# A change to a kernel

A Trainium2 kernel in raw Bass. Each change is traced through the code before it is run; then its result is given, and at the end why.

## The inputs

From the reference program:

~~~python
D_MODEL = 1024
BATCH = 1
SEQ = 256
DEPTH = 2
N_MIXERS = 2
CONV_WIDTH = 3
MLA_HEADS = 8
Q_LORA = 384
KV_LORA = 256
QK_NOPE = 128
QK_ROPE = 64
QK_HEAD = QK_NOPE + QK_ROPE
V_HEAD = 128
ROPE_THETA = 10000.0
ATTN_BLOCK = 128
PEER_HEADS = 8
PEER_KEYS = 128
PEER_EXPERTS = PEER_KEYS * PEER_KEYS
PEER_DKEY = 256
PEER_HALF = PEER_DKEY // 2
PEER_TOPK = 16
PEER_CHUNK = 128
NORM_EPS = 1e-6
kernel_name = "hybrid_shortconv_mla_peer_adaln"
_drawn_inputs = setup_inputs
def setup_inputs(seed: int = 0) -> dict:
    key = jax.random.key(seed)
    ks = jax.random.split(key, 24)
    f32 = jnp.float32
    n_conv = (DEPTH + N_MIXERS - 1) // N_MIXERS
    n_mla = DEPTH // N_MIXERS
    D = D_MODEL
    def nrm(k, shape, std):
        return jax.random.normal(k, shape, f32) * std
    def gain(k, shape):
        return 1.0 + 0.02 * jax.random.normal(k, shape, f32)
    x = jax.random.normal(ks[0], (BATCH, SEQ, D), f32)
    c = jax.random.normal(ks[1], (BATCH, D), f32)
    positions = jnp.broadcast_to(jnp.arange(SEQ, dtype=jnp.int32)[None, :], (BATCH, SEQ))
    return {
        "x": x,
        "c": c,
        "positions": positions,
        "tok_norm": gain(ks[2], (DEPTH, D)),
        "ch_norm": gain(ks[3], (DEPTH, D)),
        "ada_w": nrm(ks[4], (DEPTH, D, 6 * D), 0.5 * D ** -0.5),
        "ada_b": nrm(ks[5], (DEPTH, 6 * D), 0.02),
        "conv_in_w": nrm(ks[6], (n_conv, D, 3 * D), D ** -0.5),
        "conv_w": nrm(ks[7], (n_conv, CONV_WIDTH, D), CONV_WIDTH ** -0.5),
        "conv_out_w": nrm(ks[8], (n_conv, D, D), D ** -0.5),
        "mla_in_w": nrm(ks[9], (n_mla, D, Q_LORA + KV_LORA + QK_ROPE), D ** -0.5),
        "q_a_norm": gain(ks[10], (n_mla, Q_LORA)),
        "kv_a_norm": gain(ks[11], (n_mla, KV_LORA)),
        "q_b_w": nrm(ks[12], (n_mla, Q_LORA, MLA_HEADS * QK_HEAD), Q_LORA ** -0.5),
        "kv_b_w": nrm(ks[13], (n_mla, KV_LORA, MLA_HEADS * (QK_NOPE + V_HEAD)), KV_LORA ** -0.5),
        "q_norm": gain(ks[14], (n_mla, QK_HEAD)),
        "k_norm": gain(ks[15], (n_mla, QK_HEAD)),
        "mla_out_w": nrm(ks[16], (n_mla, MLA_HEADS * V_HEAD, D), (MLA_HEADS * V_HEAD) ** -0.5),
        "peer_q_w": nrm(ks[17], (DEPTH, D, PEER_HEADS * PEER_DKEY), D ** -0.5),
        "peer_subkeys": nrm(ks[18], (DEPTH, PEER_HEADS, 2, PEER_KEYS, PEER_HALF), PEER_HALF ** -0.5),
        "peer_u": nrm(ks[19], (DEPTH, PEER_EXPERTS, D), D ** -0.5),
        "peer_v": nrm(ks[20], (DEPTH, PEER_EXPERTS, D), 0.5),
    }
def setup_inputs(seed=0):
    import zlib
    import numpy as np
    out = dict(_drawn_inputs(seed))
    spreads = {}
    factors = {'tok_norm': 3.017,
     'ch_norm': 19.67,
     'q_a_norm': 8.0,
     'kv_a_norm': 8.0,
     'q_norm': 8.0,
     'k_norm': 8.0}
    for name, (base, spread) in spreads.items():
        noise = np.random.default_rng([zlib.crc32(name.encode()), seed]).standard_normal(out[name].shape)
        drawn = base * np.exp(spread * noise) if base else spread * noise
        out[name] = __import__('jax').numpy.asarray(drawn.astype(out[name].dtype))
    for name, factor in factors.items():
        out[name] = (out[name] * factor).astype(out[name].dtype)
    return out
~~~

## The kernel

This version passes the check below. Parts that the changes do not touch are left out, as marked.

~~~python
from contextlib import ExitStack
import numpy as np
import concourse.bass as bass
from concourse import mybir
F32 = mybir.dt.float32
F32R = mybir.dt.float32r
BF16 = mybir.dt.bfloat16
F16 = mybir.dt.float16
U32 = mybir.dt.uint32
I32 = mybir.dt.int32
ALU = mybir.AluOpType
ACT = mybir.ActivationFunctionType
AX = mybir.AxisListType
P = 128
D = 1024
KB = D // P
T = 256
TT = T // P
HEADS = 8
Q_LORA, KV_LORA, ROPE, NOPE, VH = 384, 256, 64, 128, 128
HALF_ROPE = ROPE // 2
QB, KVB = Q_LORA // P, KV_LORA // P
KEYS, TOPK = 128, 16
PAIRS = 2 * HEADS
SEL = HEADS * TOPK
# ... lines 26 to 32 stand in the diff
GROUPS = T // GT
G_SCALE = 2.0 ** 14
NEG = -3.0e38
C_ID, C_ONE, C_MASK, C_ROW, C_IOTA, C_ROWCOL, C_FREQ = 0, 128, 256, 640, 1152, 1168, 1172
C_N = 1176
V_TOK, V_CH, V_ADAB, V_CONV, V_QA, V_KVA, V_QN, V_KN = 0, 16, 32, 128, 152, 155, 157, 160
V_N = 164
STAGES = [("conv_in", 24), ("conv_out", 8), ("sel0", 32), ("ahead0", 16), ("mix0", 192), ("last0", 32),
# ... lines 41 to 43 left out
for _name, _count in [("conv_in", 24), ("conv_out", 8), ("peer_q0", 16), ("mla_in", 7), ("q_b", 6), ("k_b", 4),
# ... lines 45 to 56 left out
def program(nc, xT_in, c_in, pos_in, vec_in, con_in, ada_in, pan_in, key_in, iota_in, u_in, v_in, out):
    ctx = ExitStack()
    with ctx:
        def sb(name, shape, dt=F32):
            return ctx.enter_context(nc.sbuf_tensor(name, shape, dt))
        def sem(name):
            return ctx.enter_context(nc.semaphore(name))
        xT = sb("xT", [P, KB * T])
        con = sb("con", [P, C_N])
        vec = sb("vec", [P, V_N])
# ... lines 67 to 80 stand in the diff
        ia_t = sb("ia_t", [P, T], BF16)
        ib_t = sb("ib_t", [P, T], BF16)
        g32_t = sb("g32_t", [P, T])
        gh_t = sb("gh_t", [P, T], F16)
        gl_t = sb("gl_t", [P, T], F16)
        hot_b = sb("hot_b", [P, 2, KEYS * GT], BF16)
        hot_a = sb("hot_a", [P, 2, QUART * GT], BF16)
        hot_gh = sb("hot_gh", [P, 2, QUART * GT], F16)
        hot_gl = sb("hot_gl", [P, 2, QUART * GT], F16)
        w32 = sb("w32", [P, 2 * T])
        wt_hi = sb("wt_hi", [P, 2, 2 * T], F32R)
        wt_lo = sb("wt_lo", [P, 2, 2 * T], F32R)
        zero = sb("zero", [P, P], F32R)
# ... lines 94 to 101 left out
        top_i = ring_g[:, 5632:6144].bitcast(U32).rearrange("p (t n) -> p t n", t=TT)
        best_v = ring_g[:, 6144:6400].rearrange("p (t n) -> p t n", t=TT)
        best_p = ring_g[:, 6400:6656].bitcast(U32).rearrange("p (t n) -> p t n", t=TT)
        gate = ring_g[:, 6656:6912].rearrange("p (t n) -> p t n", t=TT)
        topi = ring_g[:, 6912:6976].bitcast(U32)
        bestp = ring_g[:, 6976:7008].bitcast(U32)
        dec_u = ring_g[:, 7040:7296].bitcast(U32).rearrange("p (x n) -> p x n", x=2)
# ... lines 109 to 114 stand in the diff
        conv_t = arena[:, 3072:3072 + T]
        qn = arena[:, 0:2048]
        qr = arena[:, 2048:3072]
        kn = arena[:, 3072:5120]
        kr = arena[:, 5120:6144]
        vv = arena[:, 6144:8192]
        sqn = arena[:, 8192:10240]
        sqr = arena[:, 10240:11264]
        rot = arena[:, 11264:12288]
        qz = arena[:, 12288:16384]
        kraw = act32[:, 0:512]
        lat = act32[:, 512:512 + 5 * T]
        smax = sb("smax", [P, 2, 2])
        ssum = sb("ssum", [P, 2, 2])
        topv = arena[:, 0:TT * 2 * TOPK]
        work = arena[:, 256:256 + TT * P]
        cand = arena[:, 512:512 + TT * 256]
        cwork = arena[:, 1024:1024 + TT * 256]
        bestv = arena[:, 1536:1536 + TT * TOPK]
# ... lines 134 to 140 left out
        ps = [ctx.enter_context(nc.psum_tensor(f"bank{b}", [P, 512], F32)) for b in range(8)]
        PAN = ps[0:2]
        STAT = ps[2]
        SC = ps[3:5]
# ... lines 145 to 156 left out
        hi_done = sem("panel_hi_ready")
        lo_done = sem("panel_lo_ready")
        pan_done = sem("panel_multiplied")
# ... lines 160 to 165 stand in the diff
        sum_ready = sem("square_sums_ready")
        rms_ready = sem("rms_ready")
        f32_ready = sem("activations_f32_ready")
        act_hi_ready = sem("activations_hi_ready")
        act_ready = sem("activations_split")
        sc_done = sem("key_scores_ready")
        sc_used = sem("key_scores_used")
        sc_seen = sem("key_scores_seen")
# ... lines 174 to 177 left out
        hot_ready = sem("one_hots_ready")
# ... lines 179 to 208 left out
        block = ctx.enter_context(nc.Block())
# ... lines 210 to 213 left out
        @block.sync
        def _(sp):
            def load(src, index, stage, j, unroll=0, it=0, width=D):
                slot, _, _, n = ring(stage, j, unroll, it)
                sp.wait_ge(lo_done, n)
                sp.dma_start(raw[:, slot, 0:width], src[bass.ds(index, 1), :, 0:width].rearrange("o p n -> p (o n)")
# ... lines 220 to 229 stand in the diff
                    for p in range(2):
                        load(pan_in, it * 2 + (DENSE[f"peer_q{l}"] + p), f"sel{l}", 2 * p, 4, it)
                        load(u_in, it * 2 + (k0 + p), f"sel{l}", 2 * p + 1, 4, it)
                with sp.Fori(0, 4) as it:
                    for j in range(4):
                        load(u_in, it * 4 + (k0 + 16 + j), f"ahead{l}", j, 4, it)
                for q in range(3):
                    with sp.Fori(0, 8) as it:
                        for e in range(4):
# ... lines 239 to 246 stand in the diff
            sp.dma_start(crow[:], c_in.partition_broadcast(P)).then_inc(s_const, 16)
            sp.dma_start(vec[:], vec_in).then_inc(s_const, 16)
# ... lines 249 to 266 stand in the diff
                load_panel("mla_in", j)
            sp.wait_ge(x_ready, 2)
            sp.dma_start(posi, pos_in.partition_broadcast(P)).then_inc(s_pos, 16)
            for j in range(RAW, 7):
                load_panel("mla_in", j)
            for j in range(6):
                load_panel("q_b", j, width=2 * Q_LORA)
            for j in range(4):
                load_panel("k_b", j, width=2 * KV_LORA)
            for j in range(2):
                load_panel("v_b", j)
            with sp.Fori(0, 2) as it:
                for j in range(4):
                    load_panel("mla_out", j, 4, it)
            sp.wait_ge(act_ready, 6)
            sp.dma_start(keys, key_in[1]).then_inc(s_key, 16)
            load_experts(1)
            sp.wait_ge(x_ready, 4)
            sp.dma_start(out, xT[:]).then_inc(s_out, 16)
            sp.wait_ge(s_out, 16)
        @block.tensor
        def _(pe):
# ... lines 289 to 296 left out
            def wait_panel(stage, j, unroll=0, it=0):
                _, half, _, n = ring(stage, j, unroll, it)
# ... lines 299 to 301 left out
            def full_panel(stage, j, unroll=0, it=0):
                half = wait_panel(stage, j, unroll, it)
                product(PAN[j % 2][:, 0:T], half, 0, KB, 0).then_inc(pan_done, 1)
# ... lines 305 to 309 left out
            def wait_split(stage, j, unroll, it):
                _, half, _, n = ring(stage, j, unroll, it)
                pe.wait_ge(lo_done, n + RAW)
                return half
            def u_panel(l, stage, j, unroll, it, nth, bank):
                half = wait_split(stage, j, unroll, it)
                pe.wait_ge(pan_read[l], nth)
                product(bank[:, 0:T], half, 0, KB, 0).then_inc(pan_done, 1)
            def v_panel(stage, j, unroll, it, par, e):
                half = wait_split(stage, j, unroll, it)
# ... lines 320 to 327 left out
            def scatter(l, par, count):
                pe.wait_ge(hot_ready, count)
                pe.wait_ge(g_read, count)
# ... lines 331 to 337 left out
            def peer(l):
# ... lines 339 to 341 left out
                with pe.Fori(0, 8) as it:
                    for p in range(2):
# ... lines 344 to 346 left out
                        pe.wait_ge(sc_used, it * 2 + (16 * l + p + 1))
# ... lines 348 to 350 left out
                        mm.then_inc(sc_done, 1)
                for t in range(TT):
                    pe.wait_ge(dec_done, TT * l + t + 1)
                    for n, src in enumerate((eab[:, (2 * t) * SEL:(2 * t + 1) * SEL],
                                             eab[:, (2 * t + 1) * SEL:(2 * t + 2) * SEL], gate[:, t, :])):
                        mm = pe.transpose(GB[t][:, n * P:(n + 1) * P], src, ident)
                    mm.then_inc(idx_done, 1)
                with pe.Fori(0, 4) as it:
                    for j in range(4):
                        scatter(l, j % 2, it * 4 + (64 * l + j + 1))
                        u_panel(l, f"ahead{l}", j, 4, it, it * 4 + (33 + j), PAN[j % 2])
                for n in range(4):
                    pe.matmul(YB[n][:], zero[:], act_hi[:, 0:512], start=True, stop=False, skip_group_check=True)
                for q in range(3):
                    with pe.Fori(0, 8) as it:
                        for s in range(2):
                            j = 64 * q + 4 * s
# ... lines 368 to 375 stand in the diff
                        pe.wait_ge(wt_ready, it * 2 + (64 * l + 48 + s + 1))
                        v_panel(f"last{l}", 2 * s, 4, it, s, 0)
                        v_panel(f"last{l}", 2 * s + 1, 4, it, s, 1)
                pe.wait_ge(y_copied, l + 1)
                for t in range(TT):
                    for g in range(2):
                        if 2 * t + g >= 2:
                            pe.wait_ge(yt_added, 4 * l + 2 * t + g - 1)
                        for k in range(4):
                            o = t * D + (4 * g + k) * P
# ... lines 386 to 388 left out
            def attention():
# ... lines 390 to 401 left out
                for j in range(6):
                    half = wait_panel("q_b", j)
                    product(PAN[j % 2][:, 0:T], half, 0, QB, 0)
                    product(PAN[j % 2][:, T:2 * T], half, Q_LORA, QB, 0).then_inc(pan_done, 1)
                for j in range(4):
                    half = wait_panel("k_b", j)
                    product(PAN[j % 2][:, 0:T], half, 0, KVB, QB)
                    product(PAN[j % 2][:, T:2 * T], half, KV_LORA, KVB, QB).then_inc(pan_done, 1)
# ... lines 410 to 419 left out
                for i in range(8):
# ... lines 421 to 423 left out
                    for e in range(2):
# ... lines 425 to 427 left out
                        for x in range(2):
                            row = (h % 4) if i < 4 else 0
# ... lines 430 to 472 left out
            pe.sem_inc(pan_done, 2)
            pe.sem_inc(g_done, 2)
# ... lines 475 to 488 left out
        def _(act):
            def split_hi(stage, j, unroll=0, it=0, width=D):
                slot, half, count, n = ring(stage, j, unroll, it)
                act.wait_ge(landed[slot], count)
                act.wait_ge(pan_done, n)
                nc.scalar.copy(w_hi[:, half, 0:width], raw[:, slot, 0:width]).then_inc(hi_done, 1)
            def split_act(n, src, width):
                act.wait_ge(f32_ready, n)
                nc.scalar.copy(act_hi[:, 0:width], src).then_inc(act_hi_ready, 1)
# ... lines 498 to 504 left out
            def gelu(l, stage, j, unroll, it, bank, slot):
                act.wait_ge(pan_done, ring(stage, j, unroll, it)[3] + 2)
                nc.scalar.activation(ring_g[:, bass.ds(slot * T, T)], bank[:, 0:T], ACT.Gelu).then_inc(pan_read[l], 1)
            def copy_gates(quarter, par, count, token0):
                act.wait_ge(g_done, count + 2)
# ... lines 510 to 512 left out
            def split_weighted(par, count):
                act.wait_ge(w_mul, count)
                nc.scalar.copy(wt_hi[:, par, :], w32[:]).then_inc(wt_hi_ready, 1)
            def peer(l):
                normalise(2 * l + 2)
                split_act([3, 7][l], act32, KB * T)
                act.sem_inc(pan_read[l], 2)
                with act.Fori(0, 8) as it:
                    for p in range(2):
                        split_hi(f"sel{l}", 2 * p + 1, 4, it)
                        act.wait_ge(pan_done, ring(f"sel{l}", 2 * p, 4, it)[3] + 2)
                        nc.scalar.copy(q_sb[:, p, :], PAN[0][:, 0:T]).then_inc(pan_read[l], 1)
                        split_hi(f"sel{l}", 2 * p + 2, 4, it)
                        gelu(l, f"sel{l}", 2 * p + 1, 4, it, PAN[1], it * 2 + p)
                act.wait_ge(gate_in, l + 1)
                nc.scalar.activation(gate, gate, ACT.Exp).then_inc(gate_exp, 1)
                with act.Fori(0, 4) as it:
                    for j in range(4):
# ... lines 531 to 557 stand in the diff
                i.then_inc(y_copied, 1)
            act.sem_inc(g_read, 2)
            act.wait_ge(s_const, 80)
            nc.scalar.activation(crow[:], crow[:], ACT.Silu).then_inc(s_silu, 1)
            split_hi("conv_in", 0)
# ... lines 563 to 565 left out
            with act.Fori(0, 2) as it:
                for j in range(12):
                    split_hi("conv_in", j + 1, 12, it)
            split_act(2, act32, KB * T)
            with act.Fori(0, 2) as it:
# ... lines 571 to 596 left out
            for i in range(8):
# ... lines 598 to 605 left out
                nc.scalar.activation(rms[:], (OV, STAT)[i % 2][:], ACT.Sqrt, bias=eps[:], scale=1.0 / QK_HEAD
                                     ).then_inc(head_rms, 1)
            for i in range(HEADS + 1):
                if i < HEADS:
                    act.wait_ge(s_masked, i + 1)
                    for t, (c0, c1) in enumerate(((0, P), (P, 3 * P))):
                        e = nc.scalar.activation(s_sb[:, i % 2, c0:c1], s_sb[:, i % 2, c0:c1], ACT.Exp,
                                                 bias=smax[:, i % 2, t:t + 1], scale=float(QK_HEAD) ** -0.5,
                                                 accum_out=ssum[:, i % 2, t:t + 1])
                    e.then_inc(p_exp, 1)
                if i >= 1:
                    act.wait_ge(p_tr, i)
                    nc.scalar.copy(pT[:, (i - 1) % 2, :], TR[(i - 1) % 2][:, 0:384]).then_inc(p_copied, 1)
            split_act(6, act32, KB * T)
            with act.Fori(0, 2) as it:
# ... lines 621 to 626 stand in the diff
                slot, half, _, n = ring(stage, j, unroll, it)
                dve.wait_ge(hi_done, n)
                dve.tensor_tensor(w_lo[:, half, 0:width], raw[:, slot, 0:width], w_hi[:, half, 0:width].bitcast(F32),
                                  ALU.subtract).then_inc(lo_done, 1)
            def split_act(n, src, width):
                dve.wait_ge(act_hi_ready, n)
                dve.tensor_tensor(act_lo[:, 0:width], src, act_hi[:, 0:width].bitcast(F32), ALU.subtract
                                  ).then_inc(act_ready, 1)
            def wait_product(stage, j, unroll=0, it=0):
# ... lines 636 to 651 stand in the diff
                                         op0=ALU.add, op1=ALU.mult)
                dve.wait_ge(rms_ready, n)
                dve.reciprocal(rstd[:, 0:T], rms[:, 0:T])
                dve.drain()
                dve.tensor_tensor(act32.rearrange("p (k t) -> p k t", t=T), xT[:].rearrange("p (k t) -> p k t", t=T),
                                  rstd[:, 0:T].unsqueeze(1).broadcast_to([P, KB, T]), ALU.mult)
                dve.drain()
                for k in range(KB):
                    i = dve.tensor_scalar(act32[:, k * T:(k + 1) * T], act32[:, k * T:(k + 1) * T], gain[:, k:k + 1],
                                          mod[:, sh + k:sh + k + 1], ALU.mult, ALU.add)
                i.then_inc(f32_ready, 1)
            def add_to_x(stage, l, last_count):
                dve.sem_inc(evac[stage], 2)
                with dve.Fori(0, 2) as it:
                    for j in range(4):
                        split_lo(stage, j + 1, 4, it)
                        wait_product(stage, j, 4, it)
                        xk = xT[:, bass.ds((it * 4 + j) * T, T)]
                        dve.scalar_tensor_tensor(out=xk, in0=PAN[j % 2][:, 0:T],
                                                 scalar=mod[:, bass.ds(it * 4 + (j + mod_col(l, 2)), 1)], in1=xk,
# ... lines 672 to 678 stand in the diff
                for t in range(TT):
                    dve.max_index(idx[t][:, 0:8], vals[t][:, 0:8], src[t])
                for t in range(TT):
# ... lines 682 to 687 stand in the diff
                dve.drain()
                for t in range(TT):
                    dve.max_index(idx[t][:, 8:16], vals[t][:, 8:16], spare[t])
            def select(l):
# ... lines 692 to 721 stand in the diff
                                  ).then_inc(gate_in, 1)
                for t in tiles:
                    dve.tensor_scalar(dec_u[:, 0, :], best_p[:, t, :], 4, None, ALU.logical_shift_right)
                    dve.tensor_scalar(dec_u[:, 1, :], best_p[:, t, :], 15, None, ALU.bitwise_and)
                    dve.tensor_copy(tif, top_i[:, t, :])
                    dve.drain()
                    dve.tensor_copy(dec_f, dec_u.rearrange("p x n -> p (x n)"))
                    for x in range(2):
                        dve.drain()
                        e4 = eq.rearrange("p (h k j) -> p h k j", h=HEADS, k=TOPK)
                        place = dec_f[:, x * SEL:(x + 1) * SEL].rearrange("p (h k) -> p h k", k=TOPK)
                        dve.tensor_tensor(e4, place.unsqueeze(3).broadcast_to([P, HEADS, TOPK, TOPK]),
                                          con[:, C_IOTA:C_IOTA + TOPK].unsqueeze(1).unsqueeze(1)
                                          .broadcast_to([P, HEADS, TOPK, TOPK]), ALU.is_equal)
                        dve.drain()
                        key = tif.rearrange("p (h x j) -> p h x j", h=HEADS, x=2)[:, :, x, :]
                        dve.tensor_tensor(e4, e4, key.unsqueeze(2).broadcast_to([P, HEADS, TOPK, TOPK]), ALU.mult)
# ... lines 739 to 741 left out
                    if t == 0:
                        dve.wait_ge(gate_exp, l + 1)
                        dve.tensor_reduce(esum, hk(gate), AX.X, ALU.add)
# ... lines 745 to 747 left out
                        dve.tensor_tensor(hk(gate), hk(gate), esum.unsqueeze(2).broadcast_to([P, TT * HEADS, TOPK]),
                                          ALU.mult)
                    dve.drain()
                    dve.sem_inc(dec_done, 1)
                for t in tiles:
                    dve.wait_ge(idx_done, TT * l + t + 1)
                    c = slice(t * P, (t + 1) * P)
                    dve.tensor_copy(ia_t[:, c], GB[t][:, 0:P])
                    dve.tensor_copy(ib_t[:, c], GB[t][:, P:2 * P])
                    dve.tensor_scalar(g32_t[:, c], GB[t][:, 2 * P:3 * P], G_SCALE, None, ALU.mult)
                dve.drain()
                dve.tensor_copy(gh_t[:], g32_t[:])
# ... lines 760 to 776 stand in the diff
                dve.tensor_tensor(w32[:], ring_g[:, bass.ds(slot * T, 2 * T)], arena[:, bass.ds(key * T, 2 * T)],
                                  ALU.mult).then_inc(w_mul, 1)
            def split_weighted(par, count):
                dve.wait_ge(wt_hi_ready, count)
                dve.tensor_tensor(wt_lo[:, par, :], w32[:], wt_hi[:, par, :].bitcast(F32), ALU.subtract
                                  ).then_inc(wt_ready, 1)
# ... lines 783 to 814 stand in the diff
                        for k in range(4):
                            kk = 4 * g + k
                            xk = xT[:, kk * T + t * P:kk * T + (t + 1) * P]
                            c = mod_col(l, 5) + kk
                            i = dve.scalar_tensor_tensor(out=xk, in0=GB[g][:, k * P:(k + 1) * P],
                                                         scalar=mod[:, c:c + 1], in1=xk, op0=ALU.mult, op1=ALU.add)
                        i.then_inc(yt_added, 1)
                dve.drain()
                dve.sem_inc(x_ready, 1)
# ... lines 824 to 828 left out
            def reduced(out_ap, shift):
                dve.tensor_scalar(tmp, ang, 1.0 / TWO_PI, shift / TWO_PI, ALU.mult, ALU.add)
# ... lines 831 to 835 left out
                src = ang
                for part in (PI_1, PI_2, PI_3):
                    dve.scalar_tensor_tensor(out=out_ap, in0=tmp, scalar=-part, in1=src, op0=ALU.mult, op1=ALU.add)
                    dve.drain()
                    src = out_ap
# ... lines 841 to 856 left out
            def attention():
# ... lines 858 to 867 left out
                dve.sem_inc(evac["mla_in"], 2)
# ... lines 869 to 875 left out
                dve.sem_inc(lat_in, 1)
# ... lines 877 to 887 left out
                dve.sem_inc(evac["q_b"], 2)
                for j in range(6):
                    split_lo("q_b", j + 1, width=2 * Q_LORA if j < 5 else 2 * KV_LORA)
                    wait_product("q_b", j)
                    dve.tensor_copy(arena[:, j * 2 * T:(j + 1) * 2 * T], PAN[j % 2][:]).then_inc(evac["q_b"], 1)
                dve.sem_inc(evac["k_b"], 2)
                for j in range(4):
                    split_lo("k_b", j + 1, width=2 * KV_LORA if j < 3 else D)
                    wait_product("k_b", j)
                    dve.tensor_copy(kn[:, j * 2 * T:(j + 1) * 2 * T], PAN[j % 2][:]).then_inc(evac["k_b"], 1)
# ... lines 898 to 904 left out
                for i in range(8):
# ... lines 906 to 908 left out
                    for e in range(2):
# ... lines 910 to 915 left out
                        for x in range(2):
                            c = slice((2 * x + h // 4) * T, (2 * x + h // 4 + 1) * T)
                            src = qr[r, c] if i < 4 else kraw[r, x * T:(x + 1) * T]
# ... lines 919 to 922 left out
                    if i == 3:
                        rotate(qr)
                        for h in range(HEADS):
                            z = qz[:, 2 * h * T:(2 * h + 2) * T].rearrange("p (x t) -> p x t", t=T)
                            src = rot.rearrange("p (x i t) -> p x i t", x=2, t=T)[:, :, h // 4, :]
# ... lines 928 to 931 left out
                dve.sem_inc(qk_ready, 1)
                for i in range(HEADS + 2):
# ... lines 934 to 943 left out
                    if 1 <= i <= HEADS:
# ... lines 945 to 948 left out
                        for t, (c0, c1) in enumerate(((0, P), (P, 3 * P))):
                            n = dve.tensor_scalar(s_sb[:, h % 2, c0:c1], s_sb[:, h % 2, c0:c1],
                                                  ssum[:, h % 2, t:t + 1], None, ALU.mult)
# ... lines 952 to 957 left out
                dve.sem_inc(f32_ready, 1)
                split_act(6, act32, KB * T)
                add_to_x("mla_out", 1, 3)
            dve.memset(eps[:], EPS)
            dve.memset(zero[:].bitcast(F32), 0.0)
# ... lines 963 to 973 stand in the diff
            dve.sem_inc(evac["conv_in"], 2)
            with dve.Fori(0, 2) as it:
                for b in range(4):
                    split_lo("conv_in", 3 * b + 1, 12, it)
                    wait_product("conv_in", 3 * b, 12, it)
                    dve.tensor_copy(c_sb, PAN[3 * b % 2][:, 0:T]).then_inc(evac["conv_in"], 1)
                    split_lo("conv_in", 3 * b + 2, 12, it)
                    dve.drain()
# ... lines 982 to 990 stand in the diff
                        dve.drain()
                        dve.scalar_tensor_tensor(out=conv_t, in0=u_pad[:, i:i + T], scalar=tap(i), in1=conv_t,
                                                 op0=ALU.mult, op1=ALU.add)
                    dve.drain()
# ... lines 995 to 1001 stand in the diff
            peer(0)
            attention()
            peer(1)
def shape_constants():
# ... lines 1006 to 1014 left out
    con[:, C_IOTA:C_IOTA + TOPK] = np.arange(TOPK)
# ... lines 1016 to 1018 left out
def kernel(x, c, positions, tok_norm, ch_norm, ada_w, ada_b, conv_in_w, conv_w, conv_out_w,
# ... lines 1020 to 1028 left out
    def packed(p, per):
        n, _, w = p.shape
# ... lines 1031 to 1039 left out
    conv_in = np.stack([ci[KB:2 * KB], ci[2 * KB:3 * KB], ci[0:KB]], 1).reshape(3 * KB, P, D)
# ... lines 1041 to 1052 left out
    vec = np.concatenate(
        [cols(tok_norm), cols(ch_norm), cols(ada_b), cols(conv_w[0]), cols(q_a_norm), cols(kv_a_norm),
         cols(q_norm[0][0:NOPE])] + ropes(q_norm[0]) + [cols(k_norm[0][0:NOPE])] + ropes(k_norm[0]), 1)
    vec = np.pad(vec, ((0, 0), (0, V_N - vec.shape[1])))
# ... lines 1057 to 1076 left out
~~~

## The check

Each version is built for the chip and then run in the instruction-level simulator with its race detector on. The run must end, and the outputs must be finite and agree with the reference within bounds. A version can fail by a data race, a semaphore race, a deadlock, NaN or inf, wrong values, a read of memory that it has not written, or a refusal by the build. The simulator fills memory that was never written with NaN and refuses most reads of bytes that still belong to an earlier tile.

## Change 1, to the kernel above

~~~diff
--- before.py
+++ after.py
@@ -26,7 +26,7 @@
 EPS = 1e-6
 QK_HEAD = NOPE + ROPE
 RAW = 4
-ADA = 2
+ADA = 8
 QUART = KEYS // 4
 AHEAD = QUART
 GT = 16
@@ -67,14 +67,14 @@
         eps = sb("eps", [P, 1])
         crow = sb("crow", [P, D])
         mod = sb("mod", [P, 96])
-        ada_sum = sb("ada_sum", [P, ADA])
+        ada_sum = sb("ada_sum", [P, 4])
         gain = sb("gain", [P, KB])
         raw = sb("raw", [P, RAW, D])
         w_hi = sb("w_hi", [P, 2, D], F32R)
         w_lo = sb("w_lo", [P, 2, D], F32R)
         act_hi = sb("act_hi", [P, KB * T], F32R)
         act_lo = sb("act_lo", [P, KB * T], F32R)
-        ada = sb("ada", [P, ADA, D])
+        ada1 = sb("ada1", [P, D])
         arena = sb("arena", [P, 2 * QUART * T])
         ring_g = sb("ring_g", [P, AHEAD * T])
         iota_x = sb("iota_x", [P, KEYS * GT], BF16)
@@ -109,6 +109,7 @@
         ang = ring_g[:, 7296:7552]
         tmp = ring_g[:, 7552:7808]
         posi = ring_g[:, 7808:8064].bitcast(I32)
+        ada = arena[:, 8192:8192 + ADA * D].rearrange("p (a d) -> p a d", d=D)
         sq = arena[:, 0:2048]
         c_sb = arena[:, 2048:2048 + T]
         u_pad = arena[:, 2560:2560 + T + 2]
@@ -160,6 +161,9 @@
         evac = {n: sem(f"evacuated_{n}") for n, _ in STAGES}
         ada_landed = [sem(f"ada_landed{i}") for i in range(ADA)]
         ada_used = sem("ada_rows_used")
+        ada1_landed = sem("ada1_landed")
+        ada1_used = sem("ada1_used")
+        ada_seen = sem("ada_slot_seen_free")
         s_silu = sem("silu_c_ready")
         x_ready = sem("x_ready")
         sq_ready = sem("squares_ready")
@@ -220,10 +224,6 @@
                              ).then_inc(landed[slot], 16)
             def load_panel(stage, j, unroll=0, it=0, width=D):
                 load(pan_in, it * unroll + (DENSE[stage] + j), stage, j, unroll, it, width)
-            def load_ada(row, slot):
-                sp.wait_ge(ada_used, row + 1)
-                sp.dma_start(ada[:, slot, :], ada_in[bass.ds(row, 1)].rearrange("o p n -> p (o n)")
-                             ).then_inc(ada_landed[slot], 16)
             def load_experts(l):
                 k0 = KEYS * l
                 with sp.Fori(0, 8) as it:
@@ -239,8 +239,6 @@
                             v = k0 + q * QUART + e
                             load(u_in, it * 4 + (v + AHEAD), f"mix{l}", 64 * q + 2 * e, 8, it)
                             load(v_in, it * 4 + v, f"mix{l}", 64 * q + 2 * e + 1, 8, it)
-                            if l == 0 and e % 2:
-                                load_ada(it * 2 + (48 + 16 * q + e // 2), e // 2)
                 with sp.Fori(0, 8) as it:
                     for j in range(4):
                         load(v_in, it * 4 + (k0 + 3 * QUART + j), f"last{l}", j, 4, it)
@@ -249,18 +247,13 @@
             sp.dma_start(xT[:], xT_in).then_inc(s_const, 16)
             sp.dma_start(con[:], con_in).then_inc(s_const, 16)
             sp.dma_start(iota_x[:], iota_in).then_inc(s_const, 16)
-            with sp.Fori(0, 8) as it:
-                for j in range(ADA):
-                    load_ada(it * 2 + j, j)
             with sp.Fori(0, 2) as it:
-                for b in range(4):
-                    for j in range(3):
-                        load_panel("conv_in", 3 * b + j, 12, it)
-                    for j in range(4):
-                        load_ada(it * 16 + (16 + 4 * b + j), j % 2)
+                for j in range(12):
+                    load_panel("conv_in", j, 12, it)
             with sp.Fori(0, 2) as it:
                 for j in range(4):
                     load_panel("conv_out", j, 4, it)
+            sp.wait_ge(ada_used, 48 + ADA)
             sp.dma_start(keys, key_in[0]).then_inc(s_key, 16)
             load_experts(0)
             for j in range(RAW):
@@ -368,8 +361,8 @@
                             u_panel(l, f"mix{l}", j, 8, it, it * 4 + (49 + 32 * q + 2 * s), PAN[0])
                             pe.wait_ge(wt_ready, it * 2 + (64 * l + 16 * q + s + 1))
                             v_panel(f"mix{l}", j + 1, 8, it, s, 0)
+                            u_panel(l, f"mix{l}", j + 2, 8, it, it * 4 + (50 + 32 * q + 2 * s), PAN[1])
                             scatter(l, s, it * 2 + (64 * l + 16 * (q + 1) + s + 1))
-                            u_panel(l, f"mix{l}", j + 2, 8, it, it * 4 + (50 + 32 * q + 2 * s), PAN[1])
                             v_panel(f"mix{l}", j + 3, 8, it, s, 1)
                 with pe.Fori(0, 8) as it:
                     for s in range(2):
@@ -531,27 +524,29 @@
                         split_hi(f"ahead{l}", j + 1, 4, it)
                         copy_gates(0, j % 2, it * 4 + (64 * l + j + 1), (it * 4 + j) * GT)
                         gelu(l, f"ahead{l}", j, 4, it, PAN[j % 2], it * 4 + (16 + j))
+                split_weighted(0, 64 * l + 1)
                 for q in range(3):
                     with act.Fori(0, 8) as it:
                         for s in range(2):
                             j = 64 * q + 4 * s
                             split_hi(f"mix{l}", j + 1, 8, it)
-                            split_weighted(s, it * 2 + (64 * l + 16 * q + s + 1))
                             gelu(l, f"mix{l}", j, 8, it, PAN[0], it * 4 + 2 * s)
                             split_hi(f"mix{l}", j + 2, 8, it)
                             split_hi(f"mix{l}", j + 3, 8, it)
+                            gelu(l, f"mix{l}", j + 2, 8, it, PAN[1], it * 4 + (2 * s + 1))
                             copy_gates(q + 1, s, it * 2 + (64 * l + 16 * (q + 1) + s + 1), (it * 2 + s) * GT)
-                            gelu(l, f"mix{l}", j + 2, 8, it, PAN[1], it * 4 + (2 * s + 1))
+                            split_weighted(1 - s, it * 2 + (64 * l + 16 * q + s + 2))
                             split_hi(f"mix{l}", j + 4, 8, it)
                 def last_body(it, end):
                     for s in range(2):
                         split_hi(f"last{l}", 2 * s + 1, 4, it)
-                        split_weighted(s, it * 2 + (64 * l + 48 + s + 1))
                         if not (end and s):
+                            split_weighted(1 - s, it * 2 + (64 * l + 48 + s + 2))
+                        if not (end and s and l):
                             split_hi(f"last{l}", 2 * s + 2, 4, it)
                 with act.Fori(0, 7) as it:
                     last_body(it, False)
-                last_body(7, l == 1)
+                last_body(7, True)
                 act.wait_ge(pan_done, ring(f"last{l}", 31)[3] + 2)
                 for n in range(4):
                     i = nc.scalar.copy(yrow[:, n * 512:(n + 1) * 512], YB[n][:])
@@ -621,6 +616,19 @@
                 for j in range(4):
                     split_hi("mla_out", j + 1, 4, it)
             peer(1)
+        @block.gpsimd
+        def _(pool):
+            with pool.Fori(0, 48 // ADA) as it:
+                for j in range(ADA):
+                    pool.wait_ge(ada_used, it * ADA + (j + 1))
+                    pool.sem_inc(ada_seen, 1)
+                    pool.dma_start(ada[:, j, :], ada_in[bass.ds(it * ADA + j, 1)].rearrange("o p n -> p (o n)")
+                                   ).then_inc(ada_landed[j], 16)
+            with pool.Fori(0, 48) as it:
+                pool.wait_ge(ada1_used, it + 1)
+                pool.sem_inc(ada_seen, 1)
+                pool.dma_start(ada1[:], ada_in[bass.ds(it + 48, 1)].rearrange("o p n -> p (o n)")
+                               ).then_inc(ada1_landed, 16)
         @block.vector
         def _(dve):
             def split_lo(stage, j, unroll=0, it=0, width=D):
@@ -636,16 +644,22 @@
                 dve.wait_ge(pan_done, ring(stage, j, unroll, it)[3] + 2)
             def mod_col(l, s):
                 return l * 48 + s * KB
-            def ada_block(m):
-                for j in range(ADA):
-                    dve.wait_ge(ada_landed[j], m * 16 + 16)
-                    dve.tensor_tensor_reduce(out=ada[:, j, :], in0=ada[:, j, :], in1=crow[:], scale=1.0, scalar=0.0,
-                                             op0=ALU.mult, op1=ALU.add, accum_out=ada_sum[:, j:j + 1]
+            def modulation(col, n):
+                dve.drain()
+                dve.tensor_tensor(mod[:, bass.ds(col, n)], ada_sum[:, 0:n], vec[:, bass.ds(col + V_ADAB, n)], ALU.add)
+                dve.drain()
+            def ada_rows(m, half, landings):
+                for j in range(4):
+                    slot = half * 4 + j
+                    dve.wait_ge(ada_landed[slot], landings)
+                    dve.tensor_tensor_reduce(out=ada[:, slot, :], in0=ada[:, slot, :], in1=crow[:], scale=1.0,
+                                             scalar=0.0, op0=ALU.mult, op1=ALU.add, accum_out=ada_sum[:, j:j + 1]
                                              ).then_inc(ada_used, 1)
-                dve.drain()
-                dve.tensor_tensor(mod[:, bass.ds(m * ADA, ADA)], ada_sum[:], vec[:, bass.ds(m * ADA + V_ADAB, ADA)],
-                                  ALU.add)
-                dve.drain()
+                modulation(m * 4, 4)
+            def ada1_row(n, j):
+                dve.wait_ge(ada1_landed, n * 16 + 16)
+                dve.tensor_tensor_reduce(out=ada1[:], in0=ada1[:], in1=crow[:], scale=1.0, scalar=0.0, op0=ALU.mult,
+                                         op1=ALU.add, accum_out=ada_sum[:, j:j + 1]).then_inc(ada1_used, 1)
             def normalise(n, l, g0, s0):
                 sh, sc = mod_col(l, s0), mod_col(l, s0 + 1)
                 dve.scalar_tensor_tensor(out=gain[:], in0=mod[:, sc:sc + KB], scalar=1.0, in1=vec[:, g0:g0 + KB],
@@ -672,7 +686,7 @@
                                                  op0=ALU.mult, op1=ALU.add).then_inc(evac[stage], 1)
                 dve.drain()
                 dve.sem_inc(x_ready, 1)
-            def top16(src, vals, idx, spare, after_read=None):
+            def top16_first(src, vals, idx, spare, after_read=None):
                 for t in range(TT):
                     dve.max(vals[t][:, 0:8], src[t])
                 dve.drain()
@@ -682,6 +696,7 @@
                     r = dve.match_replace(spare[t], vals[t][:, 0:8], src[t], NEG)
                 if after_read is not None:
                     r.then_inc(after_read, 1)
+            def top16_second(vals, idx, spare):
                 dve.drain()
                 for t in range(TT):
                     dve.max(vals[t][:, 8:16], spare[t])
@@ -692,30 +707,56 @@
                 tv = lambda t, p: topv[:, (t * 2 + p) * TOPK:(t * 2 + p + 1) * TOPK]
                 ti = lambda t, p: topi[:, (t * 2 + p) * TOPK:(t * 2 + p + 1) * TOPK]
                 tiles = range(TT)
-                with dve.Fori(0, 8) as it:
-                    for p in range(2):
-                        split_lo(f"sel{l}", 2 * p + 1, 4, it)
-                        split_lo(f"sel{l}", 2 * p + 2, 4, it)
-                        dve.wait_ge(sc_done, it * 2 + (16 * l + p + 1))
-                        dve.sem_inc(sc_seen, 1)
-                        top16([SC[p][:, t * P:(t + 1) * P] for t in tiles], [tv(t, p) for t in tiles],
-                              [ti(t, p) for t in tiles], [work[:, t * P:(t + 1) * P] for t in tiles], sc_used)
+                by_tile = lambda a: a.rearrange("p (t n) -> p t n", t=TT)
+                def half_first(p, count):
+                    dve.wait_ge(sc_done, count)
+                    dve.sem_inc(sc_seen, 1)
+                    dve.drain()
+                    top16_first([SC[p][:, t * P:(t + 1) * P] for t in tiles], [tv(t, p) for t in tiles],
+                                [ti(t, p) for t in tiles], [work[:, t * P:(t + 1) * P] for t in tiles], sc_used)
+                def half_second(p):
+                    top16_second([tv(t, p) for t in tiles], [ti(t, p) for t in tiles],
+                                 [work[:, t * P:(t + 1) * P] for t in tiles])
+                pairs = [cand[:, t * 256:(t + 1) * 256] for t in tiles]
+                pairs_left = [cwork[:, t * 256:(t + 1) * 256] for t in tiles]
+                bv16 = [bestv[:, t * TOPK:(t + 1) * TOPK] for t in tiles]
+                bp16 = [bestp[:, t * TOPK:(t + 1) * TOPK] for t in tiles]
+                def pairs_first():
                     dve.drain()
                     for t in tiles:
-                        dve.tensor_tensor(cand[:, t * 256:(t + 1) * 256].rearrange("p (a b) -> p a b", b=TOPK),
+                        dve.tensor_tensor(pairs[t].rearrange("p (a b) -> p a b", b=TOPK),
                                           tv(t, 0).unsqueeze(2).broadcast_to([P, TOPK, TOPK]),
                                           tv(t, 1).unsqueeze(1).broadcast_to([P, TOPK, TOPK]), ALU.add)
                     dve.drain()
-                    top16([cand[:, t * 256:(t + 1) * 256] for t in tiles],
-                          [bestv[:, t * TOPK:(t + 1) * TOPK] for t in tiles],
-                          [bestp[:, t * TOPK:(t + 1) * TOPK] for t in tiles],
-                          [cwork[:, t * 256:(t + 1) * 256] for t in tiles])
-                    dve.drain()
-                    by_tile = lambda a: a.rearrange("p (t n) -> p t n", t=TT)
-                    dve.tensor_copy(top_i[:, :, bass.ds(it * (2 * TOPK), 2 * TOPK)], by_tile(topi))
-                    dve.tensor_copy(best_v[:, :, bass.ds(it * TOPK, TOPK)], by_tile(bestv))
-                    dve.tensor_copy(best_p[:, :, bass.ds(it * TOPK, TOPK)], by_tile(bestp))
-                    dve.drain()
+                    top16_first(pairs, bv16, bp16, pairs_left)
+                def pairs_second(head):
+                    top16_second(bv16, bp16, pairs_left)
+                    dve.drain()
+                    dve.tensor_copy(top_i[:, :, bass.ds(head * (2 * TOPK), 2 * TOPK)], by_tile(topi))
+                    dve.tensor_copy(best_v[:, :, bass.ds(head * TOPK, TOPK)], by_tile(bestv))
+                    dve.tensor_copy(best_p[:, :, bass.ds(head * TOPK, TOPK)], by_tile(bestp))
+                    dve.drain()
+                def head_step(it, first):
+                    split_lo(f"sel{l}", 1, 4, it)
+                    if not first:
+                        half_first(1, it * 2 + 16 * l)
+                        half_second(1)
+                    split_lo(f"sel{l}", 2, 4, it)
+                    if not first:
+                        pairs_first()
+                    split_lo(f"sel{l}", 3, 4, it)
+                    if not first:
+                        pairs_second(it - 1)
+                    half_first(0, it * 2 + (16 * l + 1))
+                    split_lo(f"sel{l}", 4, 4, it)
+                    half_second(0)
+                head_step(0, True)
+                with dve.Fori(1, 8) as it:
+                    head_step(it, False)
+                half_first(1, 16 * l + 16)
+                half_second(1)
+                pairs_first()
+                pairs_second(HEADS - 1)
                 hk = lambda a: a.rearrange("p t (h k) -> p (t h) k", k=TOPK)
                 bv = hk(best_v)
                 dve.tensor_tensor(hk(gate), bv, bv[:, :, 0:1].broadcast_to([P, TT * HEADS, TOPK]), ALU.subtract
@@ -760,17 +801,19 @@
                 dve.drain()
                 dve.tensor_tensor(gl_t[:], g32_t[:], gh_t[:], ALU.subtract)
                 dve.drain()
-            def one_hots(quarter, par, count, token0):
+            each = lambda a, n, token0: a[:, bass.ds(token0, GT)].unsqueeze(1).broadcast_to([P, n, GT])
+            wide = lambda a: a.rearrange("p (b t) -> p b t", t=GT)
+            def second_key_hots(par, count, token0):
                 dve.wait_ge(g_done, count)
-                each = lambda a, n: a[:, bass.ds(token0, GT)].unsqueeze(1).broadcast_to([P, n, GT])
-                wide = lambda a: a.rearrange("p (b t) -> p b t", t=GT)
-                dve.tensor_tensor(wide(hot_b[:, par, :]), each(ib_t, KEYS), wide(iota_x[:]), ALU.is_equal)
-                dve.tensor_tensor(wide(hot_a[:, par, :]), each(ia_t, QUART),
+                dve.tensor_tensor(wide(hot_b[:, par, :]), each(ib_t, KEYS, token0), wide(iota_x[:]), ALU.is_equal)
+            def first_key_hots(quarter, par, token0):
+                dve.tensor_tensor(wide(hot_a[:, par, :]), each(ia_t, QUART, token0),
                                   wide(iota_x[:, quarter * QUART * GT:(quarter + 1) * QUART * GT]), ALU.is_equal)
                 dve.drain()
-                dve.tensor_tensor(wide(hot_gh[:, par, :]), wide(hot_a[:, par, :]), each(gh_t, QUART), ALU.mult)
-                dve.tensor_tensor(wide(hot_gl[:, par, :]), wide(hot_a[:, par, :]), each(gl_t, QUART), ALU.mult
-                                  ).then_inc(hot_ready, 1)
+                for part, g in ((hot_gh, gh_t), (hot_gl, gl_t)):
+                    i = dve.tensor_tensor(wide(part[:, par, :]), wide(hot_a[:, par, :]), each(g, QUART, token0),
+                                          ALU.mult)
+                i.then_inc(hot_ready, 1)
             def weigh(slot, key, count):
                 dve.drain()
                 dve.wait_ge(g_read, count)
@@ -783,32 +826,46 @@
             def experts(l):
                 with dve.Fori(0, 4) as it:
                     for j in range(4):
-                        one_hots(0, j % 2, it * 4 + (64 * l + j + 1), (it * 4 + j) * GT)
+                        second_key_hots(j % 2, it * 4 + (64 * l + j + 1), (it * 4 + j) * GT)
+                        first_key_hots(0, j % 2, (it * 4 + j) * GT)
                         split_lo(f"ahead{l}", j + 1, 4, it)
+                weigh(0, 0, 64 * l + 16 + 2)
+                split_weighted(0, 64 * l + 1)
+                def mix_body(q, it, end):
+                    for s in range(2):
+                        j = 64 * q + 4 * s
+                        token0 = (it * 2 + s) * GT
+                        split_lo(f"mix{l}", j + 1, 8, it)
+                        second_key_hots(s, it * 2 + (64 * l + 16 * (q + 1) + s + 1), token0)
+                        split_lo(f"mix{l}", j + 2, 8, it)
+                        first_key_hots(q + 1, s, token0)
+                        split_lo(f"mix{l}", j + 3, 8, it)
+                        if l == 0:
+                            ada1_row(it * 2 + (16 * q + s), s)
+                        if end and s:
+                            weigh(0, (q + 1) % 2 * QUART, 64 * l + 16 * (q + 2) + 2)
+                        else:
+                            weigh(it * 4 + (2 * s + 2), it * 4 + (q % 2 * QUART + 2 * s + 2), 64 * l + 16 * (q + 1) + 2)
+                        split_lo(f"mix{l}", j + 4, 8, it)
+                        split_weighted(1 - s, it * 2 + (64 * l + 16 * q + s + 2))
+                    if l == 0:
+                        modulation(it * 2 + (48 + 16 * q), 2)
                 for q in range(3):
-                    with dve.Fori(0, 8) as it:
-                        for s in range(2):
-                            j = 64 * q + 4 * s
-                            key = it * 4 + (q % 2 * QUART + 2 * s)
-                            weigh(it * 4 + 2 * s, key, 64 * l + 16 * (q + 1) + 2)
-                            split_lo(f"mix{l}", j + 1, 8, it)
-                            split_weighted(s, it * 2 + (64 * l + 16 * q + s + 1))
-                            one_hots(q + 1, s, it * 2 + (64 * l + 16 * (q + 1) + s + 1), (it * 2 + s) * GT)
-                            split_lo(f"mix{l}", j + 2, 8, it)
-                            split_lo(f"mix{l}", j + 3, 8, it)
-                            split_lo(f"mix{l}", j + 4, 8, it)
-                        if l == 0:
-                            ada_block(it + (24 + 8 * q))
+                    with dve.Fori(0, 7) as it:
+                        mix_body(q, it, False)
+                    mix_body(q, 7, True)
                 def last_body(it, end):
                     for s in range(2):
-                        weigh(it * 4 + 2 * s, it * 4 + (QUART + 2 * s), 64 * l + 64 + 2)
                         split_lo(f"last{l}", 2 * s + 1, 4, it)
-                        split_weighted(s, it * 2 + (64 * l + 48 + s + 1))
                         if not (end and s):
+                            weigh(it * 4 + (2 * s + 2), it * 4 + (QUART + 2 * s + 2), 64 * l + 64 + 2)
+                        if not (end and s and l):
                             split_lo(f"last{l}", 2 * s + 2, 4, it)
+                        if not (end and s):
+                            split_weighted(1 - s, it * 2 + (64 * l + 48 + s + 2))
                 with dve.Fori(0, 7) as it:
                     last_body(it, False)
-                last_body(7, l == 1)
+                last_body(7, True)
                 for t in range(TT):
                     for g in range(2):
                         dve.wait_ge(yt_done, 4 * l + 2 * t + g + 1)
@@ -963,11 +1020,13 @@
             dve.memset(u_pad[:, 0:2], 0.0).then_inc(s_eps, 1)
             dve.sem_inc(lo_done, RAW)
             dve.sem_inc(ada_used, ADA)
+            dve.sem_inc(ada1_used, 1)
             dve.sem_inc(sc_used, 2)
             dve.wait_ge(s_const, 80)
             dve.wait_ge(s_silu, 1)
-            with dve.Fori(0, 8) as it:
-                ada_block(it)
+            with dve.Fori(0, 2) as it:
+                for half in range(2):
+                    ada_rows(it * 2 + half, half, it * 16 + 16)
             normalise(1, 0, V_TOK, 0)
             split_act(1, act32, KB * T)
             split_lo("conv_in", 0)
@@ -982,9 +1041,9 @@
                     wait_product("conv_in", 3 * b + 1, 12, it)
                     dve.tensor_tensor(u_pad[:, 2:2 + T], PAN[(3 * b + 1) % 2][:, 0:T], c_sb, ALU.mult
                                       ).then_inc(evac["conv_in"], 1)
-                    ada_block(it * 8 + (8 + 2 * b))
                     split_lo("conv_in", 3 * b + 3, 12, it)
                     dve.drain()
+                    ada_rows(it * 4 + (4 + b), b % 2, it * 32 + (16 * (b // 2) + 48))
                     tap = lambda i: vec[:, bass.ds(it * 4 + (V_CONV + i * KB + b), 1)]
                     dve.tensor_scalar(conv_t, u_pad[:, 0:T], tap(0), None, ALU.mult)
                     for i in (1, 2):
@@ -995,7 +1054,6 @@
                     wait_product("conv_in", 3 * b + 2, 12, it)
                     dve.tensor_tensor(act32[:, bass.ds((it * 4 + b) * T, T)], PAN[(3 * b + 2) % 2][:, 0:T], conv_t,
                                       ALU.mult).then_inc(evac["conv_in"], 1)
-                    ada_block(it * 8 + (9 + 2 * b))
             dve.sem_inc(f32_ready, 1)
             split_act(2, act32, KB * T)
             add_to_x("conv_out", 0, 1)
~~~

### Trace

1. Hunks in order.
 - ADA goes 2→8. `ada_sum` becomes [P,4]. SBUF `ada` is replaced by `ada1` [P,D] plus a view `arena[:, 8192:16384]`.
 - New semaphores `ada1_landed`, `ada1_used`, `ada_seen`.
 - SP loses `load_ada` and gains `sp.wait_ge(ada_used, 48 + ADA)` before `keys`.
 - PE: the second `u_panel` of a mix step moves ahead of `scatter`.
 - ACT: `split_weighted` runs one step ahead; `gelu(j+2)` moves before `copy_gates`.
 - GpSimd: new block with two DMA loops.
 - DVE: `ada_rows`, `ada1_row`, `modulation` replace `ada_block`; top-16 is split in two and pipelined; one-hots are split; `weigh` runs one step ahead; conv loses both `ada_block` calls and gains one `ada_rows`.

2. Row landings, layer 0. Row r = 8·it+j waits `ada_used` >= r+1, with preset 8. Row 8 needs 9, so row 0 has been consumed, and the slots match. DVE prologue: m=0 uses slots 0–3 at 16, m=1 slots 4–7 at 16, m=2 slots 0–3 at 32. Conv: `it * 32 + (16 * (b // 2) + 48)` gives 48, 48, 64, 64, then 80, 80, 96, 96, for rows 16–47. Slot j lands six times, 96 in all. The last `ada_used` is 8+48=56, which is the SP wait. Closed.

3. Does the arena view collide with others? Printed conv users are 0–2048, 2048–2304, 2560–2818 and 3072–3328, all below 8192. The place of `keys` is left out, but its load now follows the last row. Gate copies and attention come after DVE has gone past those rows. The DMA writes precede every read, by `dve.wait_ge(ada_landed[slot], landings)`. The GpSimd operands are SBUF and DRAM, which its queue may move.

4. Layer 1 rows. `ada1_row(it * 2 + (16 * q + s), s)` gives n=0..47 and landing count 16n+16. Pool waits `it + 1` with preset 1, so row 1 follows the reduce of row 0. `modulation(it * 2 + (48 + 16 * q), 2)` covers columns 48–95. It drains before and after, so `ada_sum` is neither read early nor overwritten early. Closed.

5. Selection counts. `half_first(1, it * 2 + 16 * l)` for head it−1 equals 2(it−1)+2. The tail waits 16l+16. PE at head it, p=1 waits `sc_used` 2·it+16l+2. With preset 2 it needs 2·it releases, and the release for (it−1, p=1) is issued after only `split_lo(1)`. That needs panel 3 of head it−1 to be done and nothing later. `half_first(0)` waits for a score needing the printed earlier releases only. The inner order of lines 344–350 is partly left out; nothing printed closes a cycle.

6. Selection buffers. Does `work` lose data between halves? Sequence: `half_first(1)`, `half_second(1)`, `half_first(0)`, `half_second(0)`; each second part finishes before the next first part, with drains between. `topi` and `topv` for p=0 are consumed by `pairs_second(it - 1)`, which ends in a drain, before `half_first(0)` rewrites them. Closed.

7. Experts counts. Before the loop one `weigh` and split make count 1. Mix counts run 2..49 within each layer (q=2, it=7, s=1: 14+32+1+2=49), and last runs 50..64. PE waits 1..64. At the end of quarter q, `weigh(0, ...)` waits for g_read 64l+16(q+2)+2, all copies of quarter q+1. ACT reaches the last copy before its `split_weighted`, and PE's scatter needs `first_key_hots`, already issued, and by `g_read` the gate copy two scatters earlier, which is before it in ACT's order. No cycle.

8. Overwriting in experts. The next `wt_hi[:, 1 - s]` replaces data used by step k−1. In mix, `split_hi(j + 3)` first waits for panel j+1 of step k, later than step k−1. In last, `split_hi(2s+1)` waits for the panel two before, exactly the second V panel of step k−1. `w32` is rewritten only after DVE has waited `wt_hi_ready`. The gelu for slots 2k and 2k+1 follows the ACT wait on w_mul for step k. Both hot buffers follow `dve.wait_ge(g_done, count)`. The PE swap keeps panel order and PAN[1] still waits its `pan_read` count. Closed.

9. Conv, front part. `u_pad` is written, then `split_lo`, `dve.drain()` and `ada_rows` come before the taps; the read is covered.

10. Conv, removed block at the end of each trip. What went with `ada_block(it * 8 + (9 + 2 * b))`? It held `dve.drain()` twice, the last being its final instruction. The old order was: tensor_tensor into `act32`, then reduces, drain, add, drain, loop end, then `dve.sem_inc(f32_ready, 1)`. The new order on the last trip (it=1, b=3) is `dve.tensor_tensor(act32[:, bass.ds((it * 4 + b) * T, T)], ...).then_inc(evac["conv_in"], 1)`, loop end, then `dve.sem_inc(f32_ready, 1)`. These lines adjoin in the diff; no drain or wait stands between.

11. Does `sem_inc` itself signal completion? The Trainium skill's PSUM page says semaphore operations run on the sequencer, which waits only for dispatch of earlier engine instructions, and that a standalone increment needs a drain or must ride on the producer. So `f32_ready` can reach 2 while columns 1792–2047 of `act32` are still being written.

12. Is ACT ordered some other way? `split_act(2, act32, KB * T)` does `act.wait_ge(f32_ready, n)` and then copies all 2048 columns. Its preceding conv loop issues `split_hi("conv_in", j + 1, 12, it)`, whose waits are `landed` and `pan_done`: neither follows this DVE write. The attached increment goes to `evac["conv_in"]`, and ACT's printed `split_act` does not wait on it. DVE's own wait on `act_hi_ready` comes after the ACT read. Any engine work emitted by the loop end is not printed, and the code elsewhere does not lean on it: `add_to_x` puts `dve.drain()` after its loop before `dve.sem_inc(x_ready, 1)`.

13. Weighing. Counts, slots, banks and the new GpSimd path close. The one fault is the lost drain before `f32_ready`: a DVE write of `act32` and an ACT read of it with no completion ordering, met in the conv stage before either expert stage. The forecast is a data race, possible in time on any schedule and visible to the race detector. The residual doubt is whether the loop end drains.

Verdict before the run: it fails with a data race (chance of passing: 10 in 100).

### Result

The version failed with a data race.

~~~text
RaceCondition: Single-core race (core 0)
READ(ring_g) without proper synchronization with prior op WRITE(ring_g) which is DVE instruction #196, but this READ is only synchronized with DVE instructions through #195.
Prior Instruction I-7204 : DVE TensorTensor out=[dt.float32@ring_g_set:R[DVE_tmp_7211][[8192, 128], [1, 256]]] in=[dt.float32@bank1_set:[[512, 128], [1, 256]], dt.float32@arena_set+3072:[[16384, 128], [1, 256]]] op=AluOpType.mult  update:S[evacuated_conv_in]++1
Current Instruction I-5193 : ACT TensorCopy wait:S[activations_f32_ready]>=2 out=[dt.float32r@act_hi_set:[[2048, 128], [1, 2048]]] in=[dt.float32@ring_g_set:[[8192, 128], [1, 2048]]]  update:S[activations_hi_ready]++1
~~~

## Trying a fix

Step 10 found this fault. DVE #196, I-7204, is the last conv product into `act32`. ACT I-5193 reads it after `activations_f32_ready` >= 2, but is synchronized only through #195. The repair puts one `dve.drain()` before the standalone increment; no other printed place shows the slip.

~~~diff
--- before.py
+++ after.py
@@ -1055,4 +1055,5 @@
                     dve.tensor_tensor(act32[:, bass.ds((it * 4 + b) * T, T)], PAN[(3 * b + 2) % 2][:, 0:T], conv_t,
                                       ALU.mult).then_inc(evac["conv_in"], 1)
+            dve.drain()
             dve.sem_inc(f32_ready, 1)
             split_act(2, act32, KB * T)
~~~

The drain finishes every conv product before `f32_ready` reaches 2, so the copy of all 2048 columns is ordered after them. It changes no count and takes no memory. The remaining risk is a second fault that this early stop hid: an aliased view in left-out lines, the halved top-16, or the shifted weighing. The printed counts and drains of those parts close on recounting, so a pass is likelier than not. Chance of passing: 85 in 100.

The patched version passed the check.

The run passed and confirms that the one drain closes the reported race; the forecast's feared second fault did not show. It was not run on a chip. The patch cures the fault at its source and takes back no part of the change. It adds one drain, which runs once per kernel. The cause needs no correction, and the code shows no other place to mend.

## Why change 1 failed

The deciding rule is on the Trainium skill's PSUM page: a semaphore operation run by the sequencer waits only for dispatch of earlier engine instructions, so a standalone increment that is to signal their completion needs a wait or an explicit drain before it. Before the change, `ada_block(it * 8 + (9 + 2 * b))` ended each `b` step with `dve.drain()`, which covered the product. By that rule a chip could also read stale `act32`; a chip is not run.

The trace in hindsight. The forecast was right. Step 10 decided it by asking what went with the removed `ada_block` call and finding its closing drain; steps 11 and 12 hold as well. Step 6 names the wrong reader for `topv`: `pairs_first` reads it, while `pairs_second` copies `topi` and does not read `topv`; both come before `half_first(0)`. The result settles the doubt of steps 12 and 13 about the loop end: the checker found the write unordered. Step 3 rested on the left-out place of `keys`, and step 5 on left-out lines of the PE loop. The patched version passed with the new row loads, selection and expert order unchanged.

To carry over. When a call is moved out of the end of a loop, list the drains inside it and check whether a standalone `sem_inc` after the loop relied on the last one to cover a write that has no increment of its own, or whose own increment goes to another semaphore.
